# A change to a kernel

A Trainium2 kernel in raw Bass. Each change is traced through the code before it is run; then its result is given, and at the end why.

## The inputs

From the reference program:

~~~python
D_MODEL = 1024
BATCH = 1
SEQ = 1024
DEPTH = 1
CHUNK = 64
N_MIXERS = 3
N_HEADS = 16
HEAD_DIM = D_MODEL // N_HEADS
Q_BLOCK = 128
SG_CHUNK = 128
SG_WIDTH = D_MODEL
SG_GROUPS = 8
SG_GROUP_DIM = SG_WIDTH // SG_GROUPS
CONV_WIDTH = 31
D_FF = 4 * D_MODEL
N_A = (DEPTH + 2) // N_MIXERS
N_B = (DEPTH + 1) // N_MIXERS
N_C = DEPTH // N_MIXERS
EPS = 1e-6
D_MIX = D_MODEL
D_POOL = D_MIX // 4
POOL_WINDOWS = (2, 4, 8, 16)
N_POOL_GROUPS = len(POOL_WINDOWS)
POOL_GROUP = D_POOL // N_POOL_GROUPS
D_RWKV = D_MIX - D_POOL
HEAD_SIZE = 64
N_RWKV_HEADS = D_RWKV // HEAD_SIZE
D_DECAY_LORA = 64
D_AAA_LORA = 64
D_GATE_LORA = 128
D_RWKV_IN = 3 * D_RWKV + D_DECAY_LORA + D_AAA_LORA + D_GATE_LORA
D_IN = D_POOL + D_RWKV_IN
N_GROUPS = 4
EXPERTS_PER_GROUP = 8
N_EXPERTS = N_GROUPS * EXPERTS_PER_GROUP
TOP_K = 2
D_EXPERT = D_MODEL // 4
ROW_BLOCK = 128
LN_EPS = 1e-5
LNX_EPS = 64e-5
DEEPNORM_ALPHA = (2.0 * DEPTH) ** 0.25
DEEPNORM_BETA = (8.0 * DEPTH) ** -0.25
def setup_inputs(seed=0):
    out = dict(first_inputs(seed))
    for name, value in second_inputs(seed + 1).items():
        if name != "x":
            out[name + "_2"] = value
    return out
def setup_inputs(seed=0):
    import zlib
    import numpy as np
    out = dict(_drawn_inputs(seed))
    spreads = {}
    factors = {'norm_mix': 4.219,
     'fox_q_norm': 5.695,
     'fox_k_norm': 6.257,
     'a0_2': 4.622,
     'k_k_2': 23.644,
     'k_a_2': 3.193,
     'lnx_b_2': 28.92,
     'ln1_b_2': 3.768,
     'router_group_b_2': 4.998,
     'router_expert_b_2': 7.635,
     'ln2_b_2': 5.52,
     'w_up_2': 4.148,
     'lnx_g_2': 3.401}
    for name, (base, spread) in spreads.items():
        noise = np.random.default_rng([zlib.crc32(name.encode()), seed]).standard_normal(out[name].shape)
        drawn = base * np.exp(spread * noise) if base else spread * noise
        out[name] = __import__('jax').numpy.asarray(drawn.astype(out[name].dtype))
    for name, factor in factors.items():
        out[name] = (out[name] * factor).astype(out[name].dtype)
    return out
~~~

## The kernel

This version passes the check below. Parts that the changes do not touch are left out, as marked.

~~~python
from contextlib import ExitStack
import concourse.bass as bass
from concourse import mybir
F32 = mybir.dt.float32
BF16 = mybir.dt.bfloat16
I32 = mybir.dt.int32
U32 = mybir.dt.uint32
ALU = mybir.AluOpType
ACT = mybir.ActivationFunctionType
AX = mybir.AxisListType
P = 128
S = 1024
# ... lines 13 to 34 left out
    def sem(self, name):
        handle = self.stack.enter_context(self.nc.semaphore(f"{self.tag}_{name}"))
        USED.append(handle)
        return handle
# ... lines 39 to 76 left out
def turned_rows(bank):
    by_piece = bank.rearrange("p (j g r) -> p r g j", j=4, g=4)
    return by_piece[:, 0, 0:2, :], by_piece[:, 0, 2:4, :]
def first_columns_of_modulation(nc, dve, bank, cols, modc, finished):
    shift, scale = turned_rows(bank)
# ... lines 82 to 879 left out
def stage_out_mlp(nc, main, tail, early, w1, w2, w_head, xres, ada_acc, b_ada, cols, modc, gates, ones, ident):
# ... lines 881 to 885 left out
    with Scope(nc, "mlp") as s:
# ... lines 887 to 957 left out
        def bank(n, name):
            extra = 0 if n < 2 else min(2 * (n - 1), 8)
            return (7 * n + PRODUCTS.index(name) + extra) % 8
# ... lines 961 to 987 left out
        with nc.Block() as block:
# ... lines 989 to 1031 left out
            def _(pe):
# ... lines 1033 to 1087 left out
                def product(n, j, name, weights, moving):
                    bank_free(n, j, name)
                    for k in range(HK):
                        last = nc.tensor.matmul(ps[:, bank(n, name), 0:QB], lhsT=weights(k), rhs=moving(k),
# ... lines 1092 to 1187 left out
            def _(act):
# ... lines 1189 to 1231 left out
                for half in range(2):
                    for j in range(FPAIRS):
# ... lines 1234 to 1237 left out
                        nc.scalar.copy(first_copy, ps[:, bank(n, "m1"), 0:QB]).then_inc(taken, 1)
# ... lines 1239 to 1253 left out
            def _(dve):
# ... lines 1255 to 1284 left out
                def add(n, name, out, product, other):
                    dve.wait_ge(up, up_at(n, product))
                    nc.vector.tensor_tensor(out, ps[:, bank(n, product), 0:QB], other, ALU.add).then_inc(part, 1)
# ... lines 1288 to 1465 left out
NPAR = 10
MU_R, MU_K, MU_V, W0, A0, K_K, K_A, R_K, LNX_G, LNX_B = range(NPAR)
# ... lines 1468 to 1474 left out
class Steps:
    def __init__(self, sem, names):
        self.sem, self.names = sem, names.split()
    def at(self, i, name):
        return i * len(self.names) + self.names.index(name) + 1
# ... lines 1480 to 1616 left out
                            done(nc.vector.tensor_tensor(dst[HS:P, lo:hi], src[HS:P, lo:hi], src[HS:P, lo - lag:hi - lag], ALU.add))
                            done(nc.vector.tensor_copy(dst[0:HS, lo:hi], src[0:HS, lo:hi]))
                        else:
                            done(nc.vector.tensor_tensor(dst[:, lo:hi], src[:, lo:hi], src[:, lo - lag:hi - lag], ALU.add))
                            src, dst, lag = dst, acc[:, (level + 1) % 2, :], 2 * lag
                    first = PAD if half == 0 else 0
                    if half == 0:
                        done(nc.vector.tensor_tensor(src[:, PAD:2 * PAD], dst[:, PAD:2 * PAD], ic[:, n, :], ALU.mult))
                        done(nc.vector.tensor_tensor(dif[:, n, 0:PAD], src[:, PAD:2 * PAD], z[:, n, PAD:2 * PAD], ALU.subtract))
                    lo = half * NB + first
                    nc.vector.scalar_tensor_tensor(out=dif[:, n, lo:(half + 1) * NB], in0=dst[:, PAD + lo:hi],
                                                   scalar=hc[:, 4 + n:5 + n], in1=z[:, n, PAD + lo:hi],
                                                   op0=ALU.mult, op1=ALU.subtract).then_inc(mapped, 1)
                for _ in finish_pass(nc, dve, copies, gate, xres, 6, ended, 0, lambda i: None):
                    pass
                nc.vector.memset(z[:, :, 0:PAD], 0.0).then_inc(cleared, 1)
                nc.vector.memset(acc[:, :, 0:PAD], 0.0).then_inc(cleared, 1)
                dve.wait_ge(ended, 15)
                dve.wait_ge(cleared, 2)
                dve.wait_ge(c_in, 48)
                for half in range(2):
                    for n in LORA:
                        lora_mix(half, n)
                    dve.wait_ge(lora, 2 * half + 2)
                    for n in POOLED:
                        pool_sums(half, n)
                        dve.wait_ge(mapped, 2 * half + POOLED.index(n) + 1)
def stage_rwkv(nc, ps, main, tail, early, pre, w_rkv, lora_up, ln_rows, lora_in, w_mix, ident):
    UT = 2 * P
    UNITS = PAIRS * WPAIRS
    NW = UT // WIN
    HALVES = P // WIN
    MID = WIN // 2 - 1
    TOP = LEVELS - 1
    with Scope(nc, "rwkv") as s:
        ws, up, par_all, gains, cst, head_of, keep = pre.ws, pre.up, pre.par_all, pre.gains, pre.cst, pre.head_of, pre.keep
        xT, mixT = main[:, :, 2 * D:3 * D], main[:, :, 0:D]
        halves = tail[:, 768:768 + UNITS * NPAR]
        rest_ka = tail[:, 1024:1024 + UNITS * NPAR]
        rk_all = tail[:, 1280:1280 + 2 * UNITS].rearrange("p (u h) -> p u h", h=2)
        mu_first, mu_count = min(MU_R, MU_K, MU_V), 3
        rest_mu = tail[:, 1280 + 2 * UNITS:1280 + (2 + mu_count) * UNITS].rearrange("p (u m) -> p u m", m=mu_count)
        causal = cst[:, 0:4, :].rearrange("p a b -> p (a b)")
        level = [cst[:, 4 + n, :] for n in range(LEVELS)]
        same_place = cst[:, 4 + LEVELS, :]
        Z = s.sb("Z", [P, 3, UT + 1])
        rkv = s.sb("rkv", [P, 3, UT])
        R, K, V = (rkv[:, n, :] for n in range(3))
        T0, LW, L, LM, SA, AG, RK, KK, SQ, EP, EN, EX = (
            early[:, n * UT:(n + 1) * UT] for n in range(12))
        ends = s.sb("ends", [P, NW + 1])
        fac_log = s.sb("fac_log", [P, NW])
        fac_exp = s.sb("fac_exp", [P, NW])
        fac_in = s.sb("fac_in", [P, NW - 1])
        n2 = s.sb("n2", [P, 2, 2])
        bon = s.sb("bon", [P, 2, 2])
        AR = early[:, 12 * UT:16 * UT].rearrange("p (a b c) -> p a b c", a=2, b=2)
        KB = s.sb("KB", [P, 2, 2, P])
        tm = s.sb("tm", [P, 2, 3, P])
        GM = tail[:, 1536:2560].rearrange("p (h w n c) -> p h w n c", h=2, w=2, n=4)
        TI = tail[:, 0:256].rearrange("p (u c) -> p u c", u=4)
        TX = tail[:, 256:512].rearrange("p (u c) -> p u c", u=4)
        XS = tail[:, 512:768].rearrange("p (u c) -> p u c", u=4)
        AW = tail[:, 2560:3072].rearrange("p (u a c) -> p u a c", u=4, a=2)
        GH = tail[:, 3072:3584].rearrange("p (u a c) -> p u a c", u=4, a=2)
        QT = s.sb("QT", [P, NW, WIN])
        ZT = s.sb("ZT", [P, NW, HS])
        ST = s.sb("ST", [P, NW, HS])
        STF = s.sb("STF", [P, HS])
        Y = s.sb("Y", [P, 2, 2, HS])
        YN = s.sb("YN", [P, 2, 2, HS])
        BV = s.sb("BV", [P, 2, 2, HS])
        stats = s.sb("stats", [P, 4, 6])
        mv = s.sb("mv", [P, 4, 2])
        rstd = s.sb("rstd", [P, 3, 4])
        def mixed(u):
            n = min(u, UNITS - 1)
            return mixT[:, 2 + n // WPAIRS, n % WPAIRS * UT:(n % WPAIRS + 1) * UT]
        w_in = [s.sem("w_in_r"), s.sem("w_in_k"), s.sem("w_in_v")]
        mixed_first, rows_in = s.sem("mixed_first"), s.sem("rows_in")
# ... lines 1697 to 1703 stand in the diff
                     " ".join(f"x{l}" + " bonus" * (l == 3) + f" t{l}" for l in range(3, TOP)) + f" x{TOP} u{TOP} gh0 gh1 q z own0 "
                     "e0 own1 e1 y_half e2 own2 e3 y")
        act_w = Steps(s.sem("act_win"), "tmkv aw0 aw0_0 aw0_1 b0 b1 b2 b3 tx_0 tx_1 x1 aw1 " + " ".join(f"x{l}" for l in range(2, LEVELS)) +
                      " gh0 gh1 z y0 y1")
        dve_w = Steps(s.sem("dve_win"), "gb0 gb1 gb2 gb3 ab0 ab1 tx0_0 tx0 gk ti0_0 ti0 ti1 tx1_0 tx1_1 tx1 ti2 tx2_0 tx2_1 tx2 bon "
                      "ti3 tx3_0 tx3_1 tx3 ti4 tx4_0 tx4_1 tx4 tx5 "
                      "stf0 q st0 stf1 st1 stf2 st2 stf3 st3")
        pool_w = Steps(s.sem("pool_win"), "bv")
        pe_y = Steps(s.sem("pe_norm"), "back")
        act_y = Steps(s.sem("act_norm"), "y_root n0 n1 n2 n3")
        dve_y = Steps(s.sem("dve_norm"), "s0 s1 s2 s3 a0 a1 a2 a3 y_eps y_inv y_nb y_out")
        pool_y = Steps(s.sem("pool_norm"), "y_g y_bv")
        pool_a = Steps(s.sem("pool_make"), "rk")
        def units():
            return [(2 * h + w, w, h) for h in range(2) for w in range(2)]
        def rows(e):
            return slice(e * WIN, (e + 1) * WIN)
        def heads(h):
            return slice(h * HS, (h + 1) * HS)
        def places():
            return [(i, w, h, e) for i, w, h in units() for e in range(HALVES)]
        def crossed():
            return [(2 * h + w, w, h, e, e ^ h) for w in range(2) for h in range(2) for e in range(HALVES)]
        def quarters(w):
            return [(2 * h + w, h, e) for h in range(2) for e in range(HALVES)]
        def wait(eng, steps, unit, name):
            if not (isinstance(unit, int) and unit < 0):
                eng.wait_ge(steps.sem, steps.at(unit, name))
        def each_unit(eng, body, around_last=None):
            for q in range(-1, UNITS + 1):
                last = q % WPAIRS == WPAIRS - 1
                nxt = q + 1 < UNITS
                if q == UNITS and around_last:
                    around_last(0)
                body(q, 0 if last else (q % WPAIRS + 1) * UT, (q + 1) // WPAIRS if last and nxt else None, q > 0, 0 <= q < UNITS, nxt)
                if q == UNITS and around_last:
                    around_last(1)
        with nc.Block() as block:
            @block.sync
            def _(sp):
                for n in range(2):
                    sp.dma_start(main[:, :, D + n * NB:D + (n + 1) * NB], w_mix[n]).then_inc(mix_in, 16)
                for p in range(1, PAIRS):
                    for n in (1, 0, 2):
                        sp.wait_ge(pe_a.sem, pe_a.at((p - 1) * WPAIRS + WPAIRS - 1, "rkv"[n]))
                        sp.dma_start(ws[:, n, :, :], w_rkv[p][:, n, :, :]).then_inc(w_in[n], 16)
                        if n == 0:
                            sp.wait_ge(pe_a.sem, pe_a.at((p - 1) * WPAIRS + WPAIRS - 1, "g"))
                            sp.dma_start(up[:], lora_up[p]).then_inc(up_in, 16)
                sp.wait_ge(mix_in, 32)
                sp.wait_ge(pe_a.sem, pe_a.at(UNITS - 1, "g"))
                for n in range(2):
                    sp.dma_start(lora_in[:, n, :], ln_rows[n].partition_broadcast(P)).then_inc(rows_in, 16)
                sp.wait_ge(rows_in, 32)
            @block.tensor
            def _(pe):
                A_BANK, B_BANK = 6, 7
                def body(q, col, new_pair, prev, win, nxt):
                    u, y = q + 1, q - 1
                    def columns(k, part):
                        return xT[part, k, (col + NB) % S:(col + NB) % S + UT]
                    def decay_and_rate(unit):
                        if unit >= UNITS:
                            return
                        if unit and unit % WPAIRS == 0:
                            pe.wait_ge(up_in, 16 * (unit // WPAIRS))
                        for n in range(2):
                            last = nc.tensor.matmul(ps[:, 4 + n, 0:UT], lhsT=up[heads(n), n, :],
                                                    rhs=lora_in[heads(n), 0, bass.ds(unit % WPAIRS * UT, UT)], start=True, stop=True)
                        last.then_inc(pe_l.sem, 1)
                    def project_keys():
                        if new_pair:
                            pe.wait_ge(w_in[1], 16 * new_pair)
                        for k in range(KT):
                            last = nc.tensor.matmul(ps[:, B_BANK, 0:UT], lhsT=ws[:, 1, k, :], rhs=columns(k, slice(0, P)),
                                                    start=(k == 0), stop=(k == KT - 1))
                        last.then_inc(pe_a.sem, 1)
                    def project(n, halves):
                        if not nxt:
                            return
                        banks = (A_BANK, 4) if n == 0 else (B_BANK, 1)
                        if 0 in halves:
                            if new_pair:
                                pe.wait_ge(w_in[n], 16 * new_pair)
                            if n == 0:
                                wait(pe, act_a, u, "a")
                            else:
                                wait(pe, act_a, u, "g")
# ... lines 1792 to 1819 left out
                    if nxt:
# ... lines 1821 to 1824 left out
                        wait(pe, act_a, u - 1, "v")
# ... lines 1826 to 1844 left out
                    def between(l):
# ... lines 1846 to 1849 left out
                        if l == 3:
# ... lines 1851 to 1854 left out
                            if nxt:
                                wait(pe, act_a, u, "kk_sq")
# ... lines 1857 to 1863 left out
                    def turn_back(bank):
                        if prev:
                            if nxt:
# ... lines 1867 to 1870 left out
                            for w in range(2):
                                last = nc.tensor.transpose(ps[:, bank, w * P:(w + 1) * P], YN[:, w, :, :].rearrange("p h d -> p (h d)"),
# ... lines 1873 to 1883 left out
                    for l in range(1, LEVELS):
# ... lines 1885 to 1891 left out
                        if win:
# ... lines 1893 to 1897 left out
                            if l == TOP and nxt:
# ... lines 1899 to 1909 left out
                    if not win:
                        turn_back(5)
                        if nxt:
# ... lines 1913 to 1919 left out
                    if nxt:
# ... lines 1921 to 1960 left out
                    if nxt:
                        wait(pe, act_a, u, "v")
# ... lines 1963 to 1976 left out
                    if nxt:
# ... lines 1978 to 1984 left out
                    y_from_h(0)
                    e_from_h(0).then_inc(pe_w.sem, 1)
                    wait(pe, act_w, q, "z")
                    wait(pe, dve_w, y, "st3")
                    wait(pe, pe_w, q, "own0")
                    e_state(0)
                    e_from_v(1)
                    e_from_h(1).then_inc(pe_w.sem, 1)
                    wait(pe, dve_w, q, "st0")
                    e_state(1)
                    wait(pe, dve_w, q, "q")
                    y_state(0)
                    y_state(1).then_inc(pe_w.sem, 1)
                    if nxt:
                        wait(pe, dve_a, u, "R")
                        gram(0)
                    wait(pe, dve_w, q, "st1")
                    wait(pe, pe_w, q, "own1")
                    e_state(2)
                    wait(pe, act_w, q, "y0")
                    y_from_v(1)
                    y_from_h(1).then_inc(pe_w.sem, 1)
                    decay_and_rate(u + 1)
                    wait(pe, dve_w, q, "st2")
                    e_state(3)
                    if nxt:
                        gram(1).then_inc(pe_a.sem, 1)
                    wait(pe, pe_w, q, "own2")
                    y_state(2)
                    y_state(3).then_inc(pe_w.sem, 1)
                def mix_first(n):
                    if n == 0:
                        pe.wait_ge(mix_in, 32)
                        wait(pe, act_w, UNITS - 1, "y1")
                        wait(pe, dve_w, UNITS - 1, "st3")
                        wait(pe, dve_y, (PAIRS - 1) * WPAIRS, "y_out")
                    for k in range(KT):
                        nc.tensor.matmul(ps[:, n, :], lhsT=mixT[:, k, 0:P], rhs=main[:, k, D + n * NB:D + (n + 1) * NB],
                                         start=(k == 0), stop=(k == KT - 1)).then_inc(mixed_first, 1)
                pe.wait_ge(cleared, 6)
                each_unit(pe, body, mix_first)
                pe.wait_ge(mixed_first, 2 * KT)
            @block.scalar
            def _(act):
                def body(q, col, new_pair, prev, win, nxt):
                    u, y = q + 1, q - 1
                    def make(*args, **kw):
                        if nxt:
                            nc.scalar.activation(*args, **kw).then_inc(act_a.sem, 1)
                    def copy(steps, dst, src):
                        nc.scalar.copy(dst, src).then_inc(steps.sem, 1)
                    def bank(b):
                        return ps[:, b, 0:UT]
                    def part_now(n, now, dst=T0):
                        make(dst[:], now, ACT.Identity, scale=rest_mu[:, min(u, UNITS - 1), n - mu_first:n - mu_first + 1])
                    def x_out(l):
                        if win:
                            wait(act, pe_w, q, f"x{l}")
                            if l == 1:
                                wait(act, act_w, q, "tx_1")
                            copy(act_w, XS[:].rearrange("p (h w) t -> p h (w t)", h=2), ps[:, 2:4, 0:2 * WIN])
                    if nxt:
                        wait(act, dve_a, u - 1, "fac_in")
                        wait(act, pe_l, u, "wa")
                        make(LW[:], ps[:, 4, 0:UT], ACT.Tanh, bias=halves[:, u * NPAR + W0:u * NPAR + W0 + 1], scale=0.5)
                        make(SA[:], ps[:, 5, 0:UT], ACT.Tanh, bias=halves[:, u * NPAR + A0:u * NPAR + A0 + 1], scale=0.5)
                    if win:
                        wait(act, pe_w, q, "turn")
                        wait(act, pool_w, y, "bv")
                        copy(act_w, tm[:, :, 1:3, :], ps[:, 0:2, 2 * P:4 * P].rearrange("p w (a b) -> p w a b", a=2))
                        copy(act_w, AW[:, 0:2, 0, :], ps[:, 0:2, 0:HS])
                        for e in range(2):
                            copy(act_w, AW[rows(1 - e), 2:4, 0, :], ps[rows(e), 0:2, HS:P])
                        for w in range(2):
                            for h in range(2):
                                nc.scalar.activation(tm[:, w, 0, heads(h)], ps[:, w, P + h * HS:P + (h + 1) * HS], ACT.Identity,
                                                     scale=n2[:, w, h:h + 1]).then_inc(act_w.sem, 1)
                        wait(act, dve_w, q, "tx0")
                        for e in range(2):
                            copy(act_w, TX[rows(1 - e), 2:4, :], XS[rows(e), 2:4, :])
# ... lines 2065 to 2073 stand in the diff
                             ps[:, 0:2, 0:2 * HS].rearrange("p h (w d) -> p h w d", w=2))
                    if nxt:
                        wait(act, act_a, u, "a")
                        make(AG[:], SA[:], ACT.Identity, bias=rest_ka[:, u * NPAR + K_A:u * NPAR + K_A + 1],
                             scale=halves[:, u * NPAR + K_A:u * NPAR + K_A + 1])
                        wait(act, dve_a, u, "fac")
                        make(EP[:], LM[:], ACT.Exp)
                        make(EN[:], LM[:], ACT.Exp, scale=-1.0)
                        make(EX[:], EX[:], ACT.Exp)
                        make(fac_exp[:], fac_log[:], ACT.Exp)
                    x_out(2)
                    if nxt:
                        wait(act, dve_a, u, "k")
                        make(SQ[:], K, ACT.Square, scale=par_all[:, u * NPAR + K_K:u * NPAR + K_K + 1])
                        make(KK[:], K, ACT.Identity, scale=par_all[:, u * NPAR + K_K:u * NPAR + K_K + 1])
                    x_out(3)
                    if prev:
                        wait(act, dve_y, y, "y_eps")
                        nc.scalar.activation(rstd[:, 1, :], rstd[:, 0, :], ACT.Sqrt).then_inc(act_y.sem, 1)
                    x_out(4)
                    if nxt:
                        wait(act, pe_a, u, "r")
                        copy(act_a, Z[:, 0, 1:], bank(6))
                    if prev:
                        wait(act, dve_y, y, "y_nb")
                        for n in range(4):
                            nc.scalar.activation(YN[:, n // 2, n % 2, :], Y[:, n // 2, n % 2, :], ACT.Identity,
                                                 scale=rstd[:, 1, n:n + 1], bias=rstd[:, 2, n:n + 1]).then_inc(act_y.sem, 1)
                    x_out(5)
                    if nxt:
                        wait(act, dve_a, u, "r_z")
                        part_now(MU_R, Z[:, 0, 1:])
                        wait(act, pe_a, u, "v")
                        copy(act_a, Z[:, 2, 1:], bank(7))
                    if win:
                        for w in range(2):
                            wait(act, pe_w, q, f"gh{w}")
                            copy(act_w, GH[:].rearrange("p (h w) a d -> p h w (a d)", w=2)[:, :, w, :],
                                 ps[:, 4 - 2 * w:6 - 2 * w, 0:P])
                    if nxt:
                        wait(act, dve_a, u, "v_z")
                        part_now(MU_V, Z[:, 2, 1:], KK)
                    if win:
                        wait(act, pe_w, q, "z")
                        copy(act_w, ZT[:].rearrange("p (w e) d -> p w e d", e=HALVES),
                             ps[:, 0:HALVES, 0:2 * HS].rearrange("p e (w d) -> p w e d", w=2))
                        for w in range(2):
                            wait(act, pe_w, q, ("y_half", "y")[w])
                            copy(act_w, Y[:, w, :, :], ps[:, 6:8, 0:HS])
                act.wait_ge(cleared, 6)
                each_unit(act, body)
            @block.gpsimd
            def _(pool):
                def body(q, col, new_pair, prev, win, nxt):
                    u, y = q + 1, q - 1
                    tt = nc.gpsimd.tensor_tensor
                    if prev:
                        gain = gains[:, (y // WPAIRS) * P:(y // WPAIRS + 1) * P].unsqueeze(1).to_broadcast([P, 2, P])
                        wait(pool, act_y, y, "n3")
                        tt(YN[:].rearrange("p w h d -> p w (h d)"), YN[:].rearrange("p w h d -> p w (h d)"), gain,
                           ALU.mult).then_inc(pool_y.sem, 1)
                        wait(pool, pool_w, y, "bv")
                        wait(pool, pool_y, y, "y_g")
                        tt(YN[:], YN[:], BV[:], ALU.add).then_inc(pool_y.sem, 1)
                        wait(pool, pool_y, y, "y_bv")
                    if win:
                        wait(pool, dve_w, q, "bon")
                        wait(pool, act_w, q, "b3")
                        tt(BV[:], tm[:, :, 2, :].rearrange("p w (h d) -> p w h d", h=2),
                           bon[:].unsqueeze(3).to_broadcast([P, 2, 2, HS]), ALU.mult).then_inc(pool_w.sem, 1)
                    if nxt:
                        wait(pool, dve_a, u, "r")
                        wait(pool, pe_a, u, "gram")
                        tt(RK[:], R, K, ALU.mult).then_inc(pool_a.sem, 1)
                each_unit(pool, body)
            @block.vector
            def _(dve):
                tt, ts, stt = nc.vector.tensor_tensor, nc.vector.tensor_scalar, nc.vector.scalar_tensor_tensor
                copy, rec, put = nc.vector.tensor_copy, nc.vector.reciprocal, nc.vector.copy_predicated
                block_of = [m.bitcast(U32).unsqueeze(1).unsqueeze(1).to_broadcast([P, 2, 2, WIN]) for m in level]
# ... lines 2154 to 2159 left out
                def body(q, col, new_pair, prev, win, nxt):
                    u, y = q + 1, q - 1
                    def make(need, ins_of, *args, **kw):
                        if nxt:
# ... lines 2164 to 2218 left out
                    get(act_a, u, "a", nxt)
# ... lines 2220 to 2225 left out
                    make("fac", copy, ends[:, 0:1], ends[:, NW:NW + 1])
                    if new_pair is not None:
                        wait(dve, dve_a, u - 1, "carry")
                        nc.vector.memset(Z[:, :, 0:1], 0.0).then_inc(zeroed, 1)
                        dve.wait_ge(zeroed, new_pair + 1)
                    t_in(1)
                    get(act_a, u, "k_part", nxt)
                    get(pool_a, q, "rk", win and nxt)
                    make(None, stt, out=K, in0=Z[:, 1, 0:UT], scalar=col_of(MU_K), in1=T0[:], op0=ALU.mult, op1=ALU.add)
# ... lines 2235 to 2237 left out
                    get(pe_a, u, "kk_sum", nxt)
                    window(None, copy, bon[:].rearrange("p w h -> p h w"), ps[:, 0:2, 0:2])
                    get(act_w, q, "b3", win and nxt)
                    make(None, ts, n2[:].rearrange("p w h -> p h w"), ps[:, 0:2, 2:4], 2.0, 2e-24, ALU.mult, ALU.max)
                    make("sq_max", rec, n2[:].rearrange("p w h -> p (w h)"), n2[:].rearrange("p w h -> p (w h)"))
                    get(act_a, u, "kk", nxt)
# ... lines 2244 to 2248 left out
                    get(act_a, u, "r", nxt)
                    make(None, tt, Z[:, 0, 1:], ps[:, 4, 0:UT], Z[:, 0, 1:], ALU.add)
# ... lines 2251 to 2253 left out
                    get(act_a, u, "ex", nxt)
                    get(pe_w, q, "turn", win)
                    make(None, stt, out=AR[:, u % 2, 0, :], in0=KK[:], scalar=-1.0, in1=EX[:], op0=ALU.mult, op1=ALU.mult)
                    get(act_a, u, "v", nxt)
                    make(None, tt, Z[:, 2, 1:], ps[:, 1, 0:UT], Z[:, 2, 1:], ALU.add)
                    if prev:
                        gate_then_out = mixed(y)
                        wait(dve, act_a, y, "g")
# ... lines 2262 to 2269 left out
                    get(act_a, u, "r_part", nxt)
                    make("r_z", stt, out=R, in0=Z[:, 0, 0:UT], scalar=col_of(MU_R), in1=T0[:], op0=ALU.mult, op1=ALU.add)
# ... lines 2272 to 2284 left out
                    get(act_a, u, "v_part", nxt)
                    make("v_z", stt, out=V, in0=Z[:, 2, 0:UT], scalar=col_of(MU_V), in1=KK[:], op0=ALU.mult, op1=ALU.add)
                    make("v", copy, Z[:, :, 0:1], Z[:, :, UT:UT + 1])
                    state_in(2)
                    if new_pair is not None or not nxt:
# ... lines 2290 to 2297 left out
                    get(act_a, u, "fac", nxt)
# ... lines 2299 to 2619 left out
def stage_experts_combine(nc, h_dram, w_gu, w_d, gu, dn, xg, over, tok_of_row, routing, y_dram, room, more_room, spare, rows, diag, hres,
# ... lines 2621 to 2623 left out
    with Scope(nc, "ex") as s:
# ... lines 2625 to 2643 left out
        plist, pg, ph, py = (ps[:, 2 * n:2 * n + 2, :] for n in range(4))
# ... lines 2645 to 3191 left out
    I = {k: np.asarray(v) for k, v in inputs.items()}
# ... lines 3193 to 3212 left out
~~~

## The check

Each version is built for the chip and then run in the instruction-level simulator with its race detector on. The run must end, and the outputs must be finite and agree with the reference within bounds. A version can fail by a data race, a semaphore race, a deadlock, NaN or inf, wrong values, a read of memory that it has not written, or a refusal by the build. The simulator fills memory that was never written with NaN and refuses most reads of bytes that still belong to an earlier tile. The race detector takes semaphore waits and drains, with what follows from them, as order. Queue order serves between TensorE's matmuls and transposes, except in the row-tile case below; on another engine it does not order a compute instruction's write after an earlier compute instruction's read, whatever the distance. It also counts as data races, when nothing orders them, two engines on one PSUM bank and 32-partition quadrant, reads included; two matmuls from different row tiles of one tiling mode into one bank and quadrant; and two Pool instructions in which different Q7 cores both read or both write the same 16 partitions, the cores being counted from each operand's start partition. A wait on an engine's compute instruction covers its earlier compute instructions. Most reads of SBUF or PSUM bytes last written under another tensor's name are refused, padding included.

## Change 1, to the kernel above

~~~diff
--- before.py
+++ after.py
@@ -1697,7 +1697,7 @@
         up_in, cleared, zeroed, mix_in = s.sem("up_in"), s.sem("cleared"), s.sem("zeroed"), s.sem("mix_in")
         pe_l = Steps(s.sem("pe_lora"), "wa")
         pe_a = Steps(s.sem("pe_make"), "g k kk_sum r v gram")
-        act_a = Steps(s.sem("act_make"), "w a k k_part g ag ep en ex fac kk_sq kk r r_part v v_part")
+        act_a = Steps(s.sem("act_make"), "w a k g k_part ag ep en ex fac kk_sq kk r r_part v v_part")
         dve_a = Steps(s.sem("dve_make"), "lw scan lm lx ends fac ends_on k sq_max n2 k_a "
                       "r_z sakk A v_z B K r R v carry fac_in")
         pe_w = Steps(s.sem("pe_win"), "turn ak_v x1 t1 x2 t2 " +
@@ -2065,9 +2065,10 @@
                     if nxt:
                         wait(act, pe_a, u, "k")
                         copy(act_a, Z[:, 1, 1:], bank(7))
-                        part_now(MU_K, bank(7))
+                    x_out(1)
+                    if nxt:
                         copy(act_a, mixed(u), ps[:, 7, UT:2 * UT])
-                    x_out(1)
+                        part_now(MU_K, Z[:, 1, 1:])
                     if win:
                         wait(act, pe_w, q, "ak_v")
                         copy(act_w, AW[:].rearrange("p (h w) a d -> p h w a d", h=2)[:, :, :, 1, :],
~~~

### Trace

1. The diff, in order.
 - `act_a`: the names "g" and "k_part" swap places. With 16 names per unit, "k" stays 3, "g" goes from 5 to 4, "k_part" from 4 to 5.
 - ScalarE body: `part_now(MU_K, bank(7))` goes. `x_out(1)` now stands before the copy to `mixed(u)`. `part_now(MU_K, Z[:, 1, 1:])` comes last, reading SBUF instead of PSUM bank 7, still writing `T0`.

2. Do the counts agree with the issue order? Before the hunk, Tanh, Tanh give w=1, a=2. The copy to `Z[:, 1, 1:]` gives 3 (k), the copy to `mixed(u)` gives 4 (g), the Identity into `T0` gives 5 (k_part), then AG gives 6 (ag). For unit 0 that is 1..6; for unit 15, say, 240+1..240+6. Each name meets its instruction, and `x_out(1)` increments only `act_w`, where x1 stays between tx_1 and aw1. The counts hold.

3. Is bank 7 released too early? PE waits on "g" in `project` before refilling `B_BANK` = 7. The bank's ScalarE readers are now k at 3 and g at 4, and k_part no longer touches it. Waiting for 4 covers both reads, so the earlier release is sound.

4. Can the later g close a cycle? `x_out(1)` waits on `pe_w` "x1", and g now follows it. PE's printed "g" wait is inside `project` for n other than 0. The lines that place that call relative to x1 are left out (1885 to 1909). The name list "g k kk_sum r v gram" puts V's projection late in the unit, after kk_sum, which belongs to `between(3)`. No printed line makes x1 depend on this unit's g. For q = -1, `win` is false and `x_out(1)` does nothing, so the first trip cannot stall here.

5. Is `T0` safe to write? `wait(act, dve_a, u - 1, "fac_in")` opens the unit and "fac_in" is the last `dve_a` name, so the previous unit's DVE readers of `T0` are past. DVE's K instruction follows `get(act_a, u, "k_part", nxt)`, now 5 rather than 4, which still names the producer. The later `part_now(MU_R, ...)` into `T0` sits after the `dve_a` "r_z" wait. This write closes.

6. Is the new operand legal? `Z[:, 1, 1:]` is [128, 256] fp32 in SBUF, the same shape as `bank(7)`, starting 4-byte aligned. ScalarE reads SBUF. No objection.

7. Who writes `Z[:, 1, 1:]` before the new read, and what orders them? The writer is `copy(act_a, Z[:, 1, 1:], bank(7))` on ScalarE, raising `act_a` to 3 on completion. The reader is on the same engine. At q = -1, u = 0: `wait(act, pe_a, u, "k")`, the Z copy, nothing from `x_out(1)`, the copy to `mixed(0)`, then the Identity reading Z. Between write and read there is no wait at all, and neither intervening copy is a fence.
 Does queue order suffice? The Trainium skill's VectorE page reports a same-engine read straight after a write as stale without a semaphore, names a ScalarE accumulator output used as the next op's scale as another case, and says AWS's compiler treats same-engine read-after-write as needing a semaphore. One intervening op removed staleness in the DVE measurement, but that is timing, not order in the race detector's terms, which are semaphore waits and drains.

8. Does a middle trip get cover? At q = 0, u = 1, `x_out(1)` waits on `pe_w` "x1" and `act_w` "tx_1". The tx_1 copy was issued before the Z copy, so its completion says nothing about the Z copy. Whether "x1" follows PE's knowledge of "k" is in left-out lines; it cannot help unit 0 in any case. At q = 16, `nxt` is false and neither access is issued.

9. Contrast within the block: `wait(act, act_a, u, "a")` stands before AG reads `SA`, another ScalarE result, several instructions later. R and V read Z in `part_now` only after "r_z" and "v_z" from DVE. The K path alone lacks a completion wait: the removed form read bank 7, which PE had filled under the "k" wait, and so needed none.

10. Weighing: counts, bank release, `T0` and operand legality close; the stall question is unsupported by printed lines. The unordered write and read of `Z[:, 1, 1:]` on ScalarE is present at the first unit on every schedule. The forecast is a data race reported there.

Verdict before the run: it fails with a data race (chance of passing: 6 in 100).

### Result

The version failed with a data race.

~~~text
RaceCondition: Single-core race (core 0)
READ(rwkv_Z) without proper synchronization with prior op WRITE(rwkv_Z) which is Activation instruction #512, but this READ is only synchronized with Activation instructions through #509.
Prior Instruction I-21624 : ACT TensorCopy wait:S[rwkv_pe_make]>=2 out=[dt.float32@rwkv_Z_set+258:[[771, 128], [1, 256]]] in=[dt.float32@mixing_ps_set+3584:[[4096, 128], [1, 256]]]  update:S[rwkv_act_make]++1
Current Instruction I-21626 : ACT Activation out=[dt.float32@all_early_set:[[4096, 128], [1, 256]]] in=[dt.float32@rwkv_Z_set+258:[[771, 128], [1, 256]], 0, dt.float32@all_tail_set+1329:[[3584, 128], [1, 1]], 0] func=ActivationFunctionType.Identity  update:S[rwkv_act_make]++1
~~~

## Trying a fix

Step 7 found this: I-21624 is the copy into `Z[:, 1, 1:]`, Activation #512, and I-21626 is the Identity of `part_now(MU_K, Z[:, 1, 1:])`, ordered only through #509. The read needs a wait for "k" of unit `u` on `act_a`.

~~~diff
--- before.py
+++ after.py
@@ -2069,4 +2069,5 @@
                     if nxt:
                         copy(act_a, mixed(u), ps[:, 7, UT:2 * UT])
+                        wait(act, act_a, u, "k")
                         part_now(MU_K, Z[:, 1, 1:])
                     if win:
~~~

The wait counts the increment of the Z copy itself, so the Identity reads finished data in every unit. That copy is already issued, so no cycle is added, and no count changes. The increment for "g" follows the counted one on the same engine, as with the existing wait for "a". What remains is a left-out wait that relied on the old place of "g" or "k_part", which seems unlikely. Chance of passing: 90 in 100.

The patched version passed the check.

The pass confirms that "k" supplies the missing order, and that the moved "g" copy and the swapped names run with it; the forecast's word on left-out waits was a guess. The patched version was not run on a chip. The patch cures the fault with no more order than needed. It gives up only the Identity's overlap with the Z copy; the release of bank 7 at "g" stays. No other printed place shows the slip.

## Why change 1 failed

The deciding rule is the check's: semaphore waits and drains, with what follows from them, count as order, while queue order serves between TensorE's matmuls and transposes, except in the row-tile case, and not between compute instructions on ScalarE. In the passing kernel `part_now` read `bank(7)`, which TensorE had filled and the "k" wait on `pe_a` covered.

On a chip, the Trainium skill's VectorE page reports stale same-engine reads, a ScalarE accumulator output used as the next op's scale included, and removal by one intervening DVE op. It measures no ScalarE read with a ScalarE copy between, so harm here is unclear and not run.

The trace in hindsight. The forecast was right, and by the real cause: step 7 decided it.

Two details are false. Step 7 says "neither intervening copy is a fence": at unit 0 one copy stands between, to `mixed(0)`. Step 8 says "At q = 16, `nxt` is false": the message's `all_tail_set+1329` equals 1280 + 2·`UNITS` + 1, so `UNITS` is 24, and `nxt` turns false only at q = 23 and 24.

Step 4 rested on left-out PE lines and guessed where V's projection falls; step 8 left x1 open likewise. The patched version keeps the moved "g" copy and the renumbering, so in the simulator they neither deadlock nor race.

To carry over. When a ScalarE operand is moved from a PSUM bank filled by TensorE to an SBUF copy that ScalarE itself made, look for order that covers the copy before the read: a wait on its own count or on a later ScalarE count, a drain, or a wait on another engine's instruction that itself came after the copy, as "r_z" and "v_z" do for R and V. An instruction between the two is not order for this checker.
